# Moving the width-16 pooling window from GpSimd to the Vector engine, with its own scratch rows and completion semaphore

A Trainium2 kernel in raw Bass, reviewed for correctness before it was run.

## The reference

~~~python
import jax, jax.numpy as jnp
from jax import lax
import numpy as np
import math
D_MODEL = 1024
BATCH = 1
SEQ = 256
DEPTH = 1
CHUNK = 64
MEM_LEN = 256
FOX_HEADS = 8
FOX_HEAD_DIM = 64
FOX_WIDTH = FOX_HEADS * FOX_HEAD_DIM
POOL_WIDTH = D_MODEL - FOX_WIDTH
POOL_WINDOWS = (2, 4, 8, 16)
POOL_GROUPS = len(POOL_WINDOWS)
POOL_GROUP_DIM = POOL_WIDTH // POOL_GROUPS
IN_COLS = 3 * FOX_WIDTH + POOL_WIDTH + FOX_HEADS
MEM_HEADS = 4
MEM_HEAD_DIM = 128
MEM_WIDTH = MEM_HEADS * MEM_HEAD_DIM
D_FF = ((-(-8 * D_MODEL // 3) + 255) // 256) * 256
Q_BLOCK = 128
EPS = 1e-6
def rmsnorm(x, g):
    xf = x.astype(jnp.float32)
    y = xf * lax.rsqrt(jnp.mean(xf * xf, axis=-1, keepdims=True) + EPS)
    return (y * g.astype(jnp.float32)).astype(x.dtype)
def forgetting_attention(q, k, v, f_logit):
    c = jnp.cumsum(jax.nn.log_sigmoid(f_logit.astype(jnp.float32)), axis=-1)
    scale = FOX_HEAD_DIM ** -0.5
    S = q.shape[2]
    outs = []
    for start in range(0, S, Q_BLOCK):
        end = start + Q_BLOCK
        qb = q[:, :, start:end]
        kb = k[:, :, :end]
        vb = v[:, :, :end]
        s = jnp.einsum('bhqd,bhkd->bhqk', qb, kb, preferred_element_type=jnp.float32) * scale
        s = s + c[:, :, start:end, None] - c[:, :, None, :end]
        qpos = start + jnp.arange(Q_BLOCK)
        kpos = jnp.arange(end)
        s = jnp.where(kpos[None, :] <= qpos[:, None], s, -jnp.inf)
        p = jax.nn.softmax(s, axis=-1)
        outs.append(jnp.einsum('bhqk,bhkd->bhqd', p.astype(vb.dtype), vb))
    return jnp.concatenate(outs, axis=2)
def multiscale_pool(p, w_pool, pool_scale):
    B, S, _ = p.shape
    pf = p.astype(jnp.float32).reshape(B, S, POOL_GROUPS, POOL_GROUP_DIM)
    cs = jnp.concatenate([jnp.zeros((B, 1, POOL_GROUPS, POOL_GROUP_DIM), jnp.float32),
                          jnp.cumsum(pf, axis=1)], axis=1)
    t = jnp.arange(S)
    outs = []
    for g, w in enumerate(POOL_WINDOWS):
        csg = cs[:, :, g]
        lower = jnp.pad(csg, ((0, 0), (w - 1, 0), (0, 0)))[:, :S]
        cnt = jnp.minimum(t + 1, w).astype(jnp.float32)[None, :, None]
        mixed = (csg[:, 1:] - lower) / cnt - pf[:, :, g]
        outs.append(jnp.einsum('bsc,cd->bsd', mixed, w_pool[g].astype(jnp.float32)))
    y = jnp.concatenate(outs, axis=-1) * pool_scale.astype(jnp.float32)
    return y.astype(p.dtype)
def head_split(t, n_heads, head_dim):
    B, S, _ = t.shape
    return t.reshape(B, S, n_heads, head_dim)
def first_inputs(seed: int = 0) -> dict:
    key = jax.random.key(seed)
    ks = jax.random.split(key, 24)
    f32 = jnp.float32
    D = D_MODEL
    def nrm(k, shape, fan_in):
        return jax.random.normal(k, shape, f32) * (fan_in ** -0.5)
    def gain(k, shape):
        return 1.0 + 0.05 * jax.random.normal(k, shape, f32)
    return {
        "x": jax.random.normal(ks[0], (BATCH, SEQ, D), f32),
        "mem": jax.random.normal(ks[1], (BATCH, MEM_LEN, D), f32),
        "g_mix": gain(ks[2], (DEPTH, D)),
        "w_in": nrm(ks[3], (DEPTH, D, IN_COLS), D),
        "b_forget": 3.0 + 0.5 * jax.random.normal(ks[4], (DEPTH, FOX_HEADS), f32),
        "g_q_fox": gain(ks[5], (DEPTH, FOX_HEAD_DIM)),
        "g_k_fox": gain(ks[6], (DEPTH, FOX_HEAD_DIM)),
        "w_pool": nrm(ks[7], (DEPTH, POOL_GROUPS, POOL_GROUP_DIM, POOL_GROUP_DIM), POOL_GROUP_DIM),
        "pool_scale": gain(ks[8], (DEPTH, POOL_WIDTH)),
        "w_out": nrm(ks[9], (DEPTH, D, D), D),
        "g_mem_q": gain(ks[10], (DEPTH, D)),
        "g_mem_kv": gain(ks[11], (DEPTH, D)),
        "w_mem_q": nrm(ks[12], (DEPTH, D, MEM_WIDTH), D),
        "w_mem_kv": nrm(ks[13], (DEPTH, D, 2 * MEM_WIDTH), D),
        "g_q_mem": gain(ks[14], (DEPTH, MEM_HEAD_DIM)),
        "g_k_mem": gain(ks[15], (DEPTH, MEM_HEAD_DIM)),
        "w_mem_out": nrm(ks[16], (DEPTH, MEM_WIDTH, D), MEM_WIDTH),
        "g_ffn": gain(ks[17], (DEPTH, D)),
        "w_gate_up": nrm(ks[18], (DEPTH, D, 2 * D_FF), D),
        "w_down": nrm(ks[19], (DEPTH, D_FF, D), D_FF),
    }
def first_block(x, mem, g_mix, w_in, b_forget, g_q_fox, g_k_fox, w_pool, pool_scale, w_out,
              g_mem_q, g_mem_kv, w_mem_q, w_mem_kv, g_q_mem, g_k_mem, w_mem_out,
              g_ffn, w_gate_up, w_down):
    B, S, _ = x.shape
    h = x
    for l in range(DEPTH):
        xn = rmsnorm(h, g_mix[l])
        z = jnp.einsum('bsd,dc->bsc', xn, w_in[l])
        q = z[..., :FOX_WIDTH]
        k = z[..., FOX_WIDTH:2 * FOX_WIDTH]
        v = z[..., 2 * FOX_WIDTH:3 * FOX_WIDTH]
        p_in = z[..., 3 * FOX_WIDTH:3 * FOX_WIDTH + POOL_WIDTH]
        f_logit = z[..., 3 * FOX_WIDTH + POOL_WIDTH:] + b_forget[l]
        q = rmsnorm(head_split(q, FOX_HEADS, FOX_HEAD_DIM), g_q_fox[l]).transpose(0, 2, 1, 3)
        k = rmsnorm(head_split(k, FOX_HEADS, FOX_HEAD_DIM), g_k_fox[l]).transpose(0, 2, 1, 3)
        v = head_split(v, FOX_HEADS, FOX_HEAD_DIM).transpose(0, 2, 1, 3)
        fox = forgetting_attention(q, k, v, f_logit.transpose(0, 2, 1))
        fox = fox.transpose(0, 2, 1, 3).reshape(B, S, FOX_WIDTH)
        pool = multiscale_pool(p_in, w_pool[l], pool_scale[l])
        h = h + jnp.einsum('bsc,cd->bsd', jnp.concatenate([fox, pool], axis=-1), w_out[l])
        hn = rmsnorm(h, g_mem_q[l])
        mn = rmsnorm(mem, g_mem_kv[l])
        mq = rmsnorm(head_split(jnp.einsum('bsd,dc->bsc', hn, w_mem_q[l]), MEM_HEADS, MEM_HEAD_DIM), g_q_mem[l])
        mkv = jnp.einsum('bmd,dc->bmc', mn, w_mem_kv[l])
        mk = rmsnorm(head_split(mkv[..., :MEM_WIDTH], MEM_HEADS, MEM_HEAD_DIM), g_k_mem[l])
        mv = head_split(mkv[..., MEM_WIDTH:], MEM_HEADS, MEM_HEAD_DIM)
        sc = jnp.einsum('bshd,bmhd->bhsm', mq, mk, preferred_element_type=jnp.float32) * (MEM_HEAD_DIM ** -0.5)
        pm = jax.nn.softmax(sc, axis=-1).astype(mv.dtype)
        mo = jnp.einsum('bhsm,bmhd->bshd', pm, mv).reshape(B, S, MEM_WIDTH)
        h = h + jnp.einsum('bsc,cd->bsd', mo, w_mem_out[l])
        hn = rmsnorm(h, g_ffn[l])
        gu = jnp.einsum('bsd,df->bsf', hn, w_gate_up[l])
        act = jax.nn.silu(gu[..., :D_FF]) * gu[..., D_FF:]
        h = h + jnp.einsum('bsf,fd->bsd', act, w_down[l])
    return h
DEPTH_2 = 2
N_A_LAYERS = DEPTH_2 // 2
N_B_LAYERS = DEPTH_2 - N_A_LAYERS
HEAD_DIM = 64
N_HEADS = D_MODEL // (2 * HEAD_DIM)
D_FF_2 = 2816
CONV_WIDTH = 3
NORM_EPS = 1e-6
def rmsnorm_2(x, g):
    xf = x.astype(jnp.float32)
    y = xf * lax.rsqrt(jnp.mean(xf * xf, axis=-1, keepdims=True) + NORM_EPS)
    return (y * g.astype(jnp.float32)).astype(x.dtype)
def swiglu(x, w_gu, w_down):
    gate, up = jnp.split(x @ w_gu, 2, axis=-1)
    return (jax.nn.silu(gate) * up) @ w_down
def short_gated_conv(xn, w_in, conv_k, w_out):
    b_gate, c_gate, z = jnp.split(xn @ w_in, 3, axis=-1)
    u = c_gate * z
    rhs = conv_k[:, None, :].astype(u.dtype)
    conv = lax.conv_general_dilated(
        u, rhs, window_strides=(1,), padding=[(CONV_WIDTH - 1, 0)],
        dimension_numbers=('NWC', 'WIO', 'NWC'), feature_group_count=u.shape[-1])
    return (b_gate * conv) @ w_out
def alibi_slopes(n_heads):
    return 2.0 ** (-8.0 * jnp.arange(1, n_heads + 1, dtype=jnp.float32) / n_heads)
def shared_kv(h, kv_norm_g, w_kv):
    Bsz, S, _ = h.shape
    k_flat, v_flat = jnp.split(rmsnorm_2(h, kv_norm_g) @ w_kv, 2, axis=-1)
    k = k_flat.reshape(Bsz, S, N_HEADS, 2, HEAD_DIM)
    v = v_flat.reshape(Bsz, S, N_HEADS, 2 * HEAD_DIM)
    return k, v
def diff_attention(xn, k, v, w_q, lam_params, subln_g, w_o, lambda_init):
    Bsz, S, _ = xn.shape
    q = (xn @ w_q).reshape(Bsz, S, N_HEADS, 2, HEAD_DIM)
    lp = lam_params.astype(jnp.float32)
    lam = jnp.exp(jnp.sum(lp[0] * lp[1])) - jnp.exp(jnp.sum(lp[2] * lp[3])) + lambda_init
    scale = HEAD_DIM ** -0.5
    n_blocks = S // Q_BLOCK
    q_blocks = q.reshape(Bsz, n_blocks, Q_BLOCK, N_HEADS, 2, HEAD_DIM).swapaxes(0, 1)
    slopes = alibi_slopes(N_HEADS)
    kpos = jnp.arange(S)
    def one_block(args):
        q_blk, start = args
        qpos = start + jnp.arange(Q_BLOCK)
        dist = (qpos[:, None] - kpos[None, :]).astype(jnp.float32)
        s = jnp.einsum('bqhcd,bkhcd->bhcqk', q_blk, k,
                       preferred_element_type=jnp.float32) * scale
        s = s - slopes[None, :, None, None, None] * dist
        s = jnp.where(dist >= 0, s, -jnp.inf)
        p = jax.nn.softmax(s, axis=-1)
        a = p[:, :, 0] - lam * p[:, :, 1]
        return jnp.einsum('bhqk,bkhe->bqhe', a, v)
    o = lax.map(one_block, (q_blocks, jnp.arange(n_blocks) * Q_BLOCK))
    o = o.swapaxes(0, 1).reshape(Bsz, S, N_HEADS, 2 * HEAD_DIM).astype(jnp.float32)
    o = o * lax.rsqrt(jnp.mean(o * o, axis=-1, keepdims=True) + NORM_EPS)
    o = o * subln_g.astype(jnp.float32) * (1.0 - lambda_init)
    return o.reshape(Bsz, S, N_HEADS * 2 * HEAD_DIM).astype(xn.dtype) @ w_o
def second_inputs(seed: int = 0) -> dict:
    key = jax.random.key(seed)
    ks = jax.random.split(key, 16)
    D = D_MODEL
    nrm = lambda k, shape, fan_in: jax.random.normal(k, shape, jnp.float32) * fan_in ** -0.5
    x = jax.random.normal(ks[0], (BATCH, SEQ, D), jnp.float32)
    ffn_w_gu = nrm(ks[1], (DEPTH_2, 2, D, 2 * D_FF_2), D)
    ffn_w_down = nrm(ks[2], (DEPTH_2, 2, D_FF_2, D), D_FF_2)
    norm_g = 1.0 + 0.05 * jax.random.normal(ks[3], (DEPTH_2, 6, D), jnp.float32)
    conv_w_in = nrm(ks[4], (N_A_LAYERS, D, 3 * D), D)
    conv_k = nrm(ks[5], (N_A_LAYERS, CONV_WIDTH, D), CONV_WIDTH)
    conv_w_out = nrm(ks[6], (N_A_LAYERS, D, D), D)
    kv_norm_g = 1.0 + 0.05 * jax.random.normal(ks[7], (D,), jnp.float32)
    w_kv = nrm(ks[8], (D, 2 * D), D)
    attn_w_q = nrm(ks[9], (N_B_LAYERS, D, D), D)
    attn_lambda = 0.1 * jax.random.normal(ks[10], (N_B_LAYERS, 4, HEAD_DIM), jnp.float32)
    attn_subln_g = 1.0 + 0.05 * jax.random.normal(ks[11], (N_B_LAYERS, 2 * HEAD_DIM), jnp.float32)
    attn_w_o = nrm(ks[12], (N_B_LAYERS, D, D), D)
    return {"x": x, "ffn_w_gu": ffn_w_gu, "ffn_w_down": ffn_w_down, "norm_g": norm_g,
            "conv_w_in": conv_w_in, "conv_k": conv_k, "conv_w_out": conv_w_out,
            "kv_norm_g": kv_norm_g, "w_kv": w_kv, "attn_w_q": attn_w_q,
            "attn_lambda": attn_lambda, "attn_subln_g": attn_subln_g, "attn_w_o": attn_w_o}
def second_block(x, ffn_w_gu, ffn_w_down, norm_g, conv_w_in, conv_k, conv_w_out,
              kv_norm_g, w_kv, attn_w_q, attn_lambda, attn_subln_g, attn_w_o):
    h = x
    k = v = None
    for l in range(DEPTH_2):
        g = norm_g[l]
        if l == N_A_LAYERS:
            k, v = shared_kv(h, kv_norm_g, w_kv)
        h = h + 0.5 * rmsnorm_2(swiglu(rmsnorm_2(h, g[0]), ffn_w_gu[l, 0], ffn_w_down[l, 0]), g[1])
        xn = rmsnorm_2(h, g[2])
        if l < N_A_LAYERS:
            mix = short_gated_conv(xn, conv_w_in[l], conv_k[l], conv_w_out[l])
        else:
            j = l - N_A_LAYERS
            lambda_init = 0.8 - 0.6 * math.exp(-0.3 * l)
            mix = diff_attention(xn, k, v, attn_w_q[j], attn_lambda[j],
                                 attn_subln_g[j], attn_w_o[j], lambda_init)
        h = h + rmsnorm_2(mix, g[3])
        h = h + 0.5 * rmsnorm_2(swiglu(rmsnorm_2(h, g[4]), ffn_w_gu[l, 1], ffn_w_down[l, 1]), g[5])
    return h
def setup_inputs(seed=0):
    out = dict(first_inputs(seed))
    for name, value in second_inputs(seed + 1).items():
        if name != "x":
            out[name + "_2"] = value
    return out
def reference(
    x, mem, g_mix, w_in, b_forget, g_q_fox, g_k_fox, w_pool, pool_scale, w_out, g_mem_q,
    g_mem_kv, w_mem_q, w_mem_kv, g_q_mem, g_k_mem, w_mem_out, g_ffn, w_gate_up, w_down,
    ffn_w_gu_2, ffn_w_down_2, norm_g_2, conv_w_in_2, conv_k_2, conv_w_out_2, kv_norm_g_2,
    w_kv_2, attn_w_q_2, attn_lambda_2, attn_subln_g_2, attn_w_o_2,
):
    x = first_block(
        x, mem, g_mix, w_in, b_forget, g_q_fox, g_k_fox, w_pool, pool_scale, w_out, g_mem_q,
        g_mem_kv, w_mem_q, w_mem_kv, g_q_mem, g_k_mem, w_mem_out, g_ffn, w_gate_up, w_down,
    )
    return second_block(
        x, ffn_w_gu_2, ffn_w_down_2, norm_g_2, conv_w_in_2, conv_k_2, conv_w_out_2, kv_norm_g_2,
        w_kv_2, attn_w_q_2, attn_lambda_2, attn_subln_g_2, attn_w_o_2,
    )
_drawn_inputs = setup_inputs
def setup_inputs(seed=0):
    import zlib
    import numpy as np
    out = dict(_drawn_inputs(seed))
    spreads = {}
    factors = {'g_q_fox': 3.135,
     'g_k_fox': 3.151,
     'g_mem_q': 6.713,
     'g_mem_kv': 4.337,
     'g_q_mem': 6.553,
     'g_k_mem': 6.325,
     'g_ffn': 5.26,
     'kv_norm_g_2': 28.392,
     'attn_subln_g_2': 39.512,
     'norm_g_2': 6.601,
     'attn_lambda_2': 8.0}
    for name, (base, spread) in spreads.items():
        noise = np.random.default_rng([zlib.crc32(name.encode()), seed]).standard_normal(out[name].shape)
        drawn = base * np.exp(spread * noise) if base else spread * noise
        out[name] = __import__('jax').numpy.asarray(drawn.astype(out[name].dtype))
    for name, factor in factors.items():
        out[name] = (out[name] * factor).astype(out[name].dtype)
    return out
~~~

## The kernel before

This version passed the check below.

Parts that the change does not touch are left out, as marked.

~~~python
import math
from contextlib import ExitStack
import numpy as np
import concourse.bass as bass
from concourse import mybir
F32 = mybir.dt.float32
F32R = mybir.dt.float32r
ALU = mybir.AluOpType
ACT = mybir.ActivationFunctionType
AX = mybir.AxisListType
P = 128
S = 256
TOKS = S // P
D = 1024
KD = D // P
HALF = 512
FOX_H, FOX_DH = 8, 64
MEM_H, MEM_DH = 4, 128
DIFF_H, DIFF_DH = 8, 64
FF = 2816
FJ = FF // 256
WINDOWS = (2, 4, 8, 16)
EPS = 1e-6
NEG = -1.0e37
RING = 3
UNIT = 2048
U_IN, U_MEMKV, U_OUT, U_MQ, U_MO = 0, 8, 12, 16, 18
U_FFN = (20, 53, 102, 135, 184)
U_CIN, U_COUT = 86, 98
U_K, U_Q0, U_V0, U_Q1, U_V1, U_O = 168, 172, 174, 176, 178, 180
UNITS = 217
XT_ORDER = [("x", 8), ("mq", 8), ("mo", 4), ("ffn0", 8), ("ffn1", 8), ("cin", 8),
            ("cout", 8), ("ffn2", 8), ("ffn3", 8), ("ffn4", 8)]
XT = {}
TD = {}
# ... lines 36 to 43 left out
CHUNKS = dict(XT_ORDER)
ST = {n: i for i, n in enumerate(["h0", "mem", "h1", "h2", "h3", "y0", "h4", "y1", "h5", "y2", "h6", "y3",
                                  "h7", "y4", "h8", "y5"])}
MEAN = {n: 4.0 if n in ("y0", "y2", "y3", "y5") else 1.0 for n in ST}
H_UP = {n: i for i, n in enumerate(["mq", "ffn0", "ffn1", "cin", "ffn2", "ffn3", "q", "ffn4", "out"])}
# ... lines 49 to 51 left out
G_MIX, G_MEMKV, G_MEMQ, G_FFN, G_KV, G_POOL, G_SUB, G_QF, G_KF, G_QM, G_KM = (
    120, 128, 136, 144, 152, 160, 164, 165, 166, 167, 168)
G_ROWS2 = 49
G_ONE = 169
def n2(layer, i):
    return G_N2 + (layer * 6 + i) * KD
def build(nc, a, out):
    lambda_init = 0.8 - 0.6 * math.exp(-0.3)
    SUB_M = 1.0 / (1.0 - lambda_init) ** 2
    slopes = [2.0 ** (-8.0 * (h + 1) / DIFF_H) for h in range(DIFF_H)]
    ctx = ExitStack()
    with ctx:
        def sb(name, shape, dt=F32):
            return ctx.enter_context(nc.sbuf_tensor(name, shape, dt))
        def sem(name):
            return ctx.enter_context(nc.semaphore(name))
# ... lines 68 to 74 left out
        Z = sb("Z", [P, TOKS, 4 * HALF])
        QT = sb("QT", [P, 8, S])
        KT = sb("KT", [P, 8, S])
        VD = sb("VD", [P, TOKS, D])
# ... lines 79 to 98 left out
        CK = 64 + FOX_H
        SQ = tmp[:, :, :].rearrange("p t c -> p (t c)")
        sel = tmp[0:CK, :, :].rearrange("p t (h c) -> p (t h) c", c=P)
        selr = [t[0:CK, :].rearrange("p (h c) -> p h c", c=P) for t in (ahi, alo)]
        slopeI = [t[:, :].rearrange("p (h c) -> p h c", c=P) for t in (ahi, alo)]
        cnt16 = sb("cnt16", [P, 4, 16])
        wpool = sb("wpool", [P, 4, P])
        wf = sb("wf", [P, KD, FOX_H])
# ... lines 107 to 111 left out
        SS = sb("row_squares", [P, len(ST), TOKS, 2])
        SV = sb("row_var", [P, len(ST), TOKS])
        RS = sb("row_rstd", [P, len(ST), TOKS])
        HS = sb("head_squares", [P, 5, 16])
        HV = sb("head_var", [P, 5, 16])
        HR = sb("head_rstd", [P, 5, 16])
# ... lines 118 to 124 left out
        lsum = sb("exp_sum", [P, 32])
        epsl = sb("eps_sum2", [P, 16])
        linv = sb("exp_inv", [P, 32])
        scores = [work[:, 384 * i:384 * i + 384] for i in range(4)]
        probs = [work[:, 1536 + 384 * i:1920 + 384 * i] for i in range(4)]
        pT = [work[:, 3072 + 512 * i:3584 + 512 * i] for i in range(2)]
        gate = work[:, 0:512].rearrange("p (t c) -> p t c", t=2)
        actn = work[:, 512:1024].rearrange("p (t c) -> p t c", t=2)
        uT = work[:, 1024:1024 + 4 * (S + 2)].rearrange("p (k t) -> p k t", k=4)
        convx = QT
        qz_g = [QT[:, :, :].rearrange("p (c m) t -> p m c t", m=2),
                Z[:, :, 0:D].rearrange("p m (c t) -> p m c t", c=4)]
        mprobs = [work[:, 512 * i:512 * i + 512] for i in range(4)]
        PAD = 8
        pool_rows = Z[:, :, 0:2 * (PAD + S)].rearrange("p t (g c) -> p t g c", g=2)
        poolT = [pool_rows[:, g // 2, g % 2, :] for g in range(4)]
        kt_hi = KT[:, 4:8, :].rearrange("p c t -> p (c t)")
        win = [kt_hi[:, (PAD + S) * i:(PAD + S) * (i + 1)] for i in range(2)]
        wmean = kt_hi[:, 2 * (PAD + S):2 * (PAD + S) + S]
        mixT = gpost[:, :].rearrange("p (g t) -> p g t", g=4)
        osq = Z[:, :, 2 * HALF:3 * HALF]
        conv_places = [Z[:, :, 0:512], Z[:, :, 512:1024], Z[:, :, 1024:1536], Z[:, :, 1536:2048],
                       nat[:, :, 0:512], nat[:, :, 512:1024]]
        k_nat = [Z[:, :, 0:512], Z[:, :, 512:1024]]
        q_nat = [Z[:, :, 1024:1536], Z[:, :, 1536:2048]]
        B = [ctx.enter_context(nc.psum_tensor(f"B{i}", [P, HALF], F32)) for i in range(6)]
        T = [ctx.enter_context(nc.psum_tensor(f"T{i}", [P, HALF], F32)) for i in range(2)]
        PAIR = [(B[0], B[1]), (B[2], B[3]), (B[4], B[5])]
        TURN = [T[0], T[1], B[4], B[5]]
        TURN_LATE = [T[0], T[1], B[2], B[3]]
        def turn_banks(name):
            return TURN_LATE if name == "ffn4" else TURN
        GU = PAIR[2]
        FILL = PAIR[1]
        OUTP = (PAIR[1], PAIR[0])
        AO = (PAIR[0], PAIR[2])
        w_loaded = [sem(f"w_loaded{s}") for s in range(RING)]
# ... lines 162 to 169 left out
        mix_t, mix_hi, mix_lo = sem("fox_out_turned"), sem("fox_T_hi_written"), sem("fox_T_lo_written")
        pool_hi, pool_lo = sem("pool_T_hi_written"), sem("pool_T_lo_written")
        fill_tok0 = sem("fill_group_tok0_done")
        t_done, xt_hi, xt_lo = sem("chunk_turned"), sem("xt_hi_written"), sem("xt_lo_written")
        ssq, rstd = sem("row_squares_summed"), sem("row_rstd_ready")
        h_up = sem("h_part_updated")
        tok0_done = sem("sum_tok0_half_done")
        mq_tok0 = sem("memory_queries_tok0_done")
        ev_a, ev_d = sem("group_evacuated_tok0"), sem("group_evacuated_tok1")
        hn_sq, hn_sum, hn_r, hn_x = sem("head_squared"), sem("head_summed"), sem("head_rstd"), sem("head_normed")
        ht, ht_a, ht_d = sem("heads_turned"), sem("heads_T_bank0_out"), sem("heads_T_bank1_out")
        wf_hi_s, wf_lo_s = sem("wf_hi_written"), sem("wf_lo_written")
        f_done, f_raw, f_out = sem("f_product"), sem("f_product_out"), sem("f_logit_out")
        f_act, f_log = sem("f_exp_ln"), sem("f_log_ready")
        c_done, c_out, c_hi = sem("cumsum_done"), sem("cumsum_out"), sem("cumsum_hi_written")
        logf_0, sel_ok = sem("log_f_zeroed"), sem("selectors_ready")
        pt_done, pt_out = sem("pool_turned"), sem("pool_T_out")
        mixed_ok, py_done = sem("pool_mixed"), sem("pool_product")
        at_s, at_m, at_x, at_e, at_r, at_c, at_v = (sem("scores_done"), sem("scores_masked"), sem("row_max_ready"),
                                                    sem("exp_done"), sem("probs_turned"), sem("probs_T_out"),
                                                    sem("values_done"))
        at_o, at_a = sem("attention_out"), sem("diff_probs_ready")
        pads_ok = sem("pool_pads_zero")
        alibi_ok = sem("alibi_ready")
        eps_l = sem("eps_sum2_ready")
        kv_t, kv_hi, kv_lo = sem("kv_chunks_turned"), sem("kv_T_hi_written"), sem("kv_T_lo_written")
        q_t, q_hi, q_lo = sem("q_chunks_turned"), sem("q_T_hi_written"), sem("q_T_lo_written")
        ao_t, ao_hi, ao_lo = sem("head_pair_turned"), sem("head_pair_T_hi_written"), sem("head_pair_T_lo_written")
        qz_ok = sem("query_halves_zeroed")
        lam_ok = sem("lambda_ready")
        gate_ok, act_ok, act_t, act_hi, act_lo = (sem("gate_ready"), sem("act_ready"), sem("act_turned"),
                                                  sem("act_hi_written"), sem("act_lo_written"))
        conv_p, conv_t, conv_u, conv_c, conv_x = (sem("conv_product_ready"), sem("conv_turned"), sem("conv_u_out"),
                                                  sem("conv_taps_summed"), sem("conv_x_ready"))
        dve_step, pool_step = sem("dve_step"), sem("pool_step")
        out_done = sem("out_written")
        block = ctx.enter_context(nc.Block())
        M_S, M_X, M_E, M_R = FOX_H, 2 * FOX_H, 2 * FOX_H, FOX_H
        D_S, D_X, D_E, D_R = M_S + MEM_H, M_X + MEM_H, M_E + 2 * MEM_H, M_R + MEM_H
        HT_QF, HT_KF, HT_KM, HT_QM, HT_KD, HT_QD = 0, 1, 2, 3, 4, 6
        FEED_U, FEED_B = (1, 2, 5, 6), (3, 4, 7, 8)
        EV_IN, EV_MEMKV, EV_CIN, EV_K, EV_Q0, EV_V0, EV_Q1, EV_V1 = 0, 4, 6, 12, 14, 15, 16, 17
        EV_P = EV_IN + 3
        SLOTS = ((2, 3), (3, 2), (3, 3), (3, 2), (3, 2), (3, 3), (3, 2), (3, 2))
        HN_D = 5
        FILL_Q, FILL_V = ((3, 3), (3, 4)), ((2, 3), (3, 3), (2, 2), (1, 0))
        @block.sync
        def _(sp):
            def load(u, slot, parts):
                if not (isinstance(u, int) and u < RING):
                    sp.wait_ge(w_lo, u - RING + 1)
                for dst, src in parts:
                    sp.dma_start(dst, src).then_inc(w_loaded[slot], 16)
            def k_unit(u, w, k0, col):
                v = w.rearrange("(k p) f -> p k f", p=P)
# ... lines 225 to 245 left out
            def k_groups(u0, w, cols):
                for g, col in enumerate(cols):
                    k_unit(u0 + 2 * g, w, 0, col)
                    k_unit(u0 + 2 * g + 1, w, 4, col)
            k_groups(U_IN, a["w_in"][0], (0, 512, 1024, 1536))
            k_groups(U_MEMKV, a["w_mem_kv"][0], (0, 512))
            for n, (k0, col) in enumerate(((4, 0), (4, 512), (0, 0), (0, 512))):
                k_unit(U_OUT + n, a["w_out"][0], k0, col)
            k_groups(U_MQ, a["w_mem_q"][0], (0,))
# ... lines 255 to 266 left out
            k_groups(U_V1, a["w_kv_2"], (1536,))
            for n, (k0, col) in enumerate(((0, 0), (0, 512), (4, 0), (4, 512))):
                k_unit(U_O + n, a["attn_w_o_2"][0], k0, col)
            ffn(U_FFN[4], a["ffn_w_gu_2"][1, 1], a["ffn_w_down_2"][1, 1])
# ... lines 271 to 277 left out
        def _(pool):
            steps = [0]
            def link(ins):
                steps[0] += 1
                ins.then_inc(pool_step, 1)
# ... lines 283 to 298 left out
            pool.memset(mhalf[:, :], -0.5).then_inc(pool_step, 1)
            steps[0] += 1
            pool.wait_ge(pool_step, steps[0])
            with nc.allow_non_contiguous_dma(reason="8 columns of w_in"):
                pool.dma_start(wf[:, :, :], a["w_in"][0].rearrange("(k p) f -> p k f", p=P)[:, :, 2048:2056])\
                    .then_inc(in_small, 16)
            pool.dma_start(bf[:, :], a["b_forget"][0].partition_broadcast(P)).then_inc(in_small, 16)
            pool.dma_start(wpool[:, :, :], a["w_pool"][0].rearrange("g c d -> c g d")).then_inc(in_small, 16)
            pool.dma_start(lamp[:, :, :], a["attn_lambda_2"][0].partition_broadcast(P)).then_inc(in_small, 16)
            for dst, name in ((tri, "c_tri"), (foxmask, "c_mask"), (dist, "c_dist"), (sel, "c_sel"), (cnt16, "c_cnt")):
                full = (slice(None),) * len(dst.shape)
                pool.dma_start(dst[full], a[name][full]).then_inc(in_const, 16)
            def post_gain(b, layer, i):
                pool.wait_ge(*((h_up, 4 * (3 + b - 1) + 4) if b else (py_done, 1)))
                pool.dma_start(gpost[:, :], a["norm_g_2"][layer, i].partition_broadcast(P)).then_inc(post_in, 16)
            def windows():
                pool.wait_ge(pt_out, 2)
                pool.wait_ge(pads_ok, 3)
                for g, w in enumerate(WINDOWS):
                    src = poolT[g]
                    for level in range(g + 1):
                        d = 1 << level
                        dst = win[level % 2]
                        link(pool.tensor_tensor(dst[:, PAD:PAD + S], src[:, PAD:PAD + S], src[:, PAD - d:PAD + S - d],
                                                ALU.add))
                        src = dst
                    link(pool.tensor_scalar(wmean, src[:, PAD:PAD + S], 1.0 / w, 0.0, ALU.mult, ALU.add))
                    link(pool.tensor_tensor(wmean[:, 0:16], src[:, PAD:PAD + 16], cnt16[:, g, :], ALU.mult))
                    pool.tensor_tensor(mixT[:, g, :], wmean, poolT[g][:, PAD:PAD + S], ALU.subtract)\
                        .then_inc(mixed_ok, 1)
                    pool.wait_ge(mixed_ok, g + 1)
            def rsqrt(dst, var, src, scale, eps, done):
                link(pool.tensor_scalar(var, src, scale, eps, ALU.mult, ALU.add))
                pool.tensor_tensor(dst, var, mhalf[:, 0:dst.shape[1]], ALU.pow).then_inc(done, 1)
            def row_stat(name):
                s = ST[name]
                for t in range(TOKS):
                    pool.wait_ge(ssq, 4 * s + 2 * t + 2)
                    v = SV[:, s, t:t + 1]
                    link(pool.tensor_scalar(v, SS[:, s, t, 0:1], SS[:, s, t, 1:2], MEAN[name] * EPS, ALU.add, ALU.add))
                    pool.tensor_tensor(RS[:, s, t:t + 1], v, mhalf[:, 0:1], ALU.pow).then_inc(rstd, 1)
            def head_stat(n, count, dh, m=1.0):
# ... lines 341 to 349 left out
            pool.wait_ge(ht, 2 * HT_KF + 2)
            pool.memset(pool_rows[:, :, :, 0:PAD], 0.0).then_inc(pads_ok, 1)
            windows()
            head_stat(2, TOKS * MEM_H, MEM_DH)
            row_stat("h1")
            for t in range(TOKS):
                c = slice(t * MEM_H, t * MEM_H + MEM_H)
                pool.wait_ge(hn_sum, 3 + t + 1)
                link(pool.tensor_scalar(HV[:, 3, c], HS[:, 3, c], 1.0 / MEM_DH, EPS, ALU.mult, ALU.add))
                link(pool.tensor_tensor(HV[:, 3, c], HV[:, 3, c], mhalf[:, 0:MEM_H], ALU.pow))
                pool.tensor_tensor(HR[:, 3, c], HV[:, 3, c], RS[:, ST["h1"], t:t + 1].to_broadcast([P, MEM_H]),
                                   ALU.mult).then_inc(hn_r, 1)
# ... lines 362 to 366 left out
            row_stat("h4")
            for n, g in enumerate((2, 4)):
                pool.wait_ge(ev_a, EV_CIN + g + 1)
                pool.wait_ge(ev_d, EV_CIN + g + 1)
# ... lines 371 to 397 left out
            for p in range(4):
# ... lines 399 to 402 left out
                link(pool.tensor_tensor(e, l0, l0, ALU.mult))
                pool.tensor_scalar(epsl[:, c], epsl[:, c], SUB_M * EPS, 0.0, ALU.mult, ALU.add).then_inc(eps_l, 1)
                pool.wait_ge(hn_sum, HN_D + p + 1)
                pool.tensor_tensor(HR[:, 4, c], HV[:, 4, c], mhalf[:, 0:4], ALU.pow).then_inc(hn_r, 1)
# ... lines 407 to 411 left out
        def _(act):
# ... lines 413 to 450 left out
            def turned(name, gain_cols, u0, squares=lambda t: None, k0=0):
# ... lines 452 to 455 left out
                squares(1)
            def evac(e, u_last, dst, pair, stat):
                act.wait_ge(w_used, u_last + 1)
                act.wait_ge(rstd, 2 * ST[stat] + 1)
                act.activation(dst, pair[0][:, :], ACT.Copy, scale=RS[:, ST[stat], 0:1]).then_inc(ev_a, 1)
            def head_square(n, src, e):
                act.wait_ge(ev_a, e + 1)
# ... lines 463 to 465 left out
                act.activation(SQ[:, :].rearrange("p (t c) -> p t c", t=2), src, ACT.Square).then_inc(hn_sq, 1)
            def heads_out(n, dst, gain_col=None, scale=1.0, bank=T[0]):
                act.wait_ge(ht, 2 * n + 1)
                g = scale if gain_col is None else gains[:, gain_col:gain_col + 1]
# ... lines 470 to 478 left out
            def mem_squares(t):
                tok_squares("mem", lambda t, half: nat[:, t, half * HALF:half * HALF + HALF], t, [(in_mem[t], 16)] * 2)
            def fill_evac(g, dst, stat):
                act.wait_ge(fill_tok0, g + 1)
                act.wait_ge(rstd, 2 * ST[stat] + 1)
                act.activation(dst, FILL[0][:, :], ACT.Copy, scale=RS[:, ST[stat], 0:1]).then_inc(ev_a, 1)
            def fox_queries_out():
                act.wait_ge(ht, 2 * HT_QF + 1)
# ... lines 487 to 546 left out
            for i in range(FOX_H):
# ... lines 548 to 557 left out
                elif i == 2:
# ... lines 559 to 561 left out
                    act.activation(pool_rows[:, 0, :, PAD:PAD + S], T[1][:, :].rearrange("p (c t) -> p c t", c=2), ACT.Copy)\
                        .then_inc(pt_out, 1)
                elif i == 3:
                    mem_squares(1)
# ... lines 566 to 655 left out
                with act.Fori(1 if kv else 0, FJ - 2) as i:
                    step(i)
                step(FJ - 2, True)
                act_out(FJ - 1, last_hi)
                if kv:
                    kv_round_hi(3)
                split_at(u0 + 34)
            ffn(0, "h2", "ffn0", G_FFN)
            ffn(1, "h3", "ffn1", n2(0, 0))
            sum_squares("y0", "cin", U_FFN[1] + 32)
            turned("cin", lambda k: n2(0, 2) + k, U_CIN, lambda t: h_squares("h4", "cin", t))
            def conv_evac(g):
                evac(EV_CIN + g, U_CIN + 2 * g + 1, conv_places[g][:, 0, :], PAIR[g % 3], "h4")
            def conv_u_out(p):
                act.wait_ge(conv_t, FEED_U[p])
                if p >= 2:
                    act.wait_ge(conv_c, p - 1)
                else:
                    act.wait_ge(pads_ok, 4)
                u = T[p % 2][:, :].rearrange("p (k t) -> p k t", k=2)
                act.activation(uT[:, 2 * p % 4:2 * p % 4 + 2, 2:2 + S], u, ACT.Copy)
                for k in (2 * p, 2 * p + 1):
                    ins = act.activation(convx[:, k, :], u[:, k % 2, :], ACT.Copy,
                                         scale=gains[:, G_CONV + 16 + k:G_CONV + 17 + k])
                ins.then_inc(conv_u, 1)
            def conv_hi(p):
                act.wait_ge(conv_x, p + 1)
                act.wait_ge(w_used, U_CIN + 11 if p < 2 else U_CIN + 12)
                act.activation(xhi[:, 2 * p:2 * p + 2, :], convx[:, 2 * p:2 * p + 2, :], ACT.Copy).then_inc(xt_hi, 2)
            split_at(U_CIN + 3)
            conv_evac(0)
            for g in (1, 2, 3):
                split_at(U_CIN + 2 * g + 2, U_CIN + 2 * g + 3)
                if g == 3:
                    conv_u_out(0)
                conv_evac(g)
            split_at(U_CIN + 10)
# ... lines 693 to 792 left out
        def _(dve):
            steps = [0]
            def link(ins):
                steps[0] += 1
                ins.then_inc(dve_step, 1)
# ... lines 798 to 806 left out
            def turned_lo(name, gain_cols, t, k0=0, k1=KD):
                for k in range(k0, min(k1, CHUNKS[name])):
# ... lines 809 to 812 left out
                    dve.scalar_tensor_tensor(out=xlo[:, k, x], in0=turn_banks(name)[k // 2][:, (k % 2) * P:(k % 2) * P + P],
                                             scalar=gains[:, g:g + 1], in1=xhi[:, k, x].bitcast(F32),
                                             op0=ALU.mult, op1=ALU.subtract).then_inc(xt_lo, 1)
            def turned(name, gain_cols, u0, update=lambda t: None, late_split=None):
                update(0)
# ... lines 818 to 825 left out
                split_at(u0 + 2)
            def evac(e, u_last, dst, pair, stat):
                dve.wait_ge(w_used, u_last + 1)
                dve.wait_ge(rstd, 2 * ST[stat] + 2)
                dve.tensor_scalar(dst, pair[1][:, :], RS[:, ST[stat], 1:2], None, ALU.mult).then_inc(ev_d, 1)
            def head_sum(n, heads, dh):
                dve.wait_ge(hn_sq, n + 1)
                dve.tensor_reduce(HS[:, n, 0:TOKS * heads], SQ[:, :].rearrange("p (h d) -> p h d", d=dh), AX.X, ALU.add)\
                    .then_inc(hn_sum, 1)
            def head_scale(n, x, heads, dh):
                dve.wait_ge(hn_r, n + 1)
                v = x.rearrange("p t (h d) -> p t h d", d=dh)
                for t in range(TOKS):
                    r = HR[:, n, t * heads:(t + 1) * heads].unsqueeze(2).to_broadcast([P, heads, dh])
                    dve.tensor_tensor(v[:, t], v[:, t], r, ALU.mult).then_inc(hn_x, 1)
            def heads_out(n, dst, gain_col=None, scale=1.0, bank=T[1]):
                dve.wait_ge(ht, 2 * n + 2)
                g = scale if gain_col is None else gains[:, gain_col:gain_col + 1]
                dve.tensor_scalar(dst, bank[:, :].rearrange("p (c t) -> p c t", c=2), g, None, ALU.mult)\
                    .then_inc(ht_d, 1)
            def h_update(reader, u_last, t, pairs=PAIR):
                for half in range(2):
                    dve.wait_ge(*((w_used, u_last + 1) if t else (tok0_done, 2 * H_UP[reader] + half + 1)))
                    part = h[:, t, half * HALF:half * HALF + HALF]
                    dve.tensor_tensor(part, part, pairs[half][t][:, :], ALU.add).then_inc(h_up, 1)
            def post_update(b, stat, reader, t, pairs=PAIR):
                if t == 0:
# ... lines 853 to 855 left out
                for half in range(2):
                    c = slice(half * HALF, half * HALF + HALF)
                    dve.wait_ge(ssq, 4 * ST[stat] + 2 * t + half + 1)
                    ins = dve.tensor_tensor(tmp[:, half, :], pairs[half][t][:, :], gpost[:, c], ALU.mult)
                link(ins)
                dve.wait_ge(rstd, 2 * ST[stat] + t + 1)
                for half in range(2):
                    c = slice(half * HALF, half * HALF + HALF)
                    dve.scalar_tensor_tensor(out=h[:, t, c], in0=tmp[:, half, :], scalar=RS[:, ST[stat], t:t + 1],
                                             in1=h[:, t, c], op0=ALU.mult, op1=ALU.add).then_inc(h_up, 1)
            dve.memset(win[0], 0.0).then_inc(pads_ok, 1)
            dve.memset(win[1], 0.0).then_inc(pads_ok, 1)
            dve.memset(gains[:, G_ONE:G_ONE + 1], 1.0).then_inc(gain_ok, 1)
            dve.memset(qz_g[0][FOX_DH:P, 0], 0.0).then_inc(qz_ok, 1)
            dve.memset(qz_g[0][0:FOX_DH, 1], 0.0).then_inc(qz_ok, 1)
            dve.wait_ge(gain_T, 1)
            dve.tensor_copy(gains[:, G_MIX:G_MIX + 8], T[0][:, 0:8]).then_inc(gain_ok, 1)
            dve.wait_ge(gain_ok, 2)
            def mem_round_lo(r):
                t, k0 = r // 2, 4 * (r % 2)
                dve.wait_ge(mem_hi, 4 * r + 4)
                for j in range(4):
                    g, x = G_MEMKV + k0 + j, slice(t * P, t * P + P)
                    dve.scalar_tensor_tensor(out=ylo[:, k0 + j, x], in0=T[1][:, j * P:j * P + P],
                                             scalar=gains[:, g:g + 1], in1=yhi[:, k0 + j, x].bitcast(F32),
                                             op0=ALU.mult, op1=ALU.subtract).then_inc(mem_lo, 1)
            def fill_evac(unit, dst, stat):
                dve.wait_ge(w_used, unit + 1)
                dve.wait_ge(rstd, 2 * ST[stat] + 2)
                dve.tensor_scalar(dst, FILL[1][:, :], RS[:, ST[stat], 1:2], None, ALU.mult).then_inc(ev_d, 1)
            def row_max(i, src):
                for t, c0, c1 in ((0, 0, 128), (1, 128, 384)):
                    col = 2 * i + t
                    dve.tensor_reduce(nmax[:, col:col + 1], src[:, c0:c1], AX.X, ALU.max, negate=True)\
                        .then_inc(at_x, 1)
            def fox_max(i):
                dve.wait_ge(at_s, i + 1)
                if i >= 4:
                    dve.wait_ge(at_e, 2 * (i - 3))
                for t, c0, c1 in ((0, 0, 128), (1, 128, 384)):
                    dve.scalar_tensor_tensor(out=scores[i % 4][:, c0:c1], in0=B[i % 2][:, c0:c1],
                                             scalar=cn[:, t, i:i + 1], in1=foxmask[:, c0:c1], op0=ALU.add,
                                             op1=ALU.add).then_inc(at_m, 1)
                dve.wait_ge(at_m, 2 * i + 2)
                row_max(i, scores[i % 4])
            split_at(0)
            turned("x", lambda k: G_MIX + k, U_IN, late_split="between")
            dve.wait_ge(gain_T, 2)
            dve.tensor_copy(gains[:, 0:G_ROWS1], T[0][:, 0:G_ROWS1]).then_inc(gain_ok, 1)
# ... lines 905 to 909 left out
            dve.wait_ge(wf_hi_s, 1)
            dve.tensor_tensor(wflo[:, :, :], wf[:, :, :], wfhi[:, :, :].bitcast(F32), ALU.subtract).then_inc(wf_lo_s, 1)
            split_at(3)
            evac(EV_IN, 1, Z[:, 1, 0:512], PAIR[0], "h0")
            head_sum(0, FOX_H, FOX_DH)
            for i in range(2):
                link(dve.tensor_tensor(work[:, 64 * i:64 * i + DIFF_DH], lamp[:, 2 * i, :], lamp[:, 2 * i + 1, :], ALU.mult))
                dve.reduce_sum(lam4[:, i:i + 1], work[:, 64 * i:64 * i + DIFF_DH], AX.X).then_inc(lam_ok, 1)
            split_at(4)
# ... lines 919 to 921 left out
            for t in range(TOKS):
                dve.scalar_tensor_tensor(out=f2[:, t, :], in0=T[1][:, 8 * t:8 * t + 8], scalar=RS[:, ST["h0"], t:t + 1],
                                         in1=bf[:, :], op0=ALU.mult, op1=ALU.add).then_inc(f_out, 1)
            dve.wait_ge(f_out, 2)
            dve.scalar_tensor_tensor(out=fl[:, 1, :], in0=fl[:, 0, :], scalar=-1.0, in1=fl[:, 0, :], op0=ALU.mult,
# ... lines 927 to 929 left out
            dve.scalar_tensor_tensor(out=lam4[:, 0:1], in0=lam4[:, 3:4], scalar=-lambda_init, in1=lam4[:, 2:3],
                                     op0=ALU.add, op1=ALU.subtract).then_inc(lam_ok, 1)
            dve.wait_ge(f_act, 2)
            dve.wait_ge(logf_0, 1)
            for c in (0, 64):
                dve.scalar_tensor_tensor(out=logf[:, :, c:c + FOX_H], in0=f2, scalar=0.0,
                                         in1=fl[:, 3, :].rearrange("p (t c) -> p t c", t=2), op0=ALU.min,
                                         op1=ALU.subtract).then_inc(f_log, 1)
            evac(EV_IN + 1, 3, Z[:, 1, 512:1024], PAIR[1], "h0")
            dve.wait_ge(ht, 2 * HT_QF + 2)
# ... lines 940 to 952 left out
            low = slice(64, CK)
            dve.tensor_tensor(cT[low, :], B[3][low, 0:S], cT[low, :].bitcast(F32), ALU.subtract).then_inc(c_out, 1)
            evac(EV_IN + 2, 5, Z[:, 1, 1536:2048], PAIR[2], "h0")
            heads_out(HT_KF, KT[:, 2:4, :], G_KF)
# ... lines 957 to 961 left out
            for i in range(FOX_H):
                if i == 0:
                    mem_round_lo(1)
                elif i == 1:
                    mem_round_lo(3)
                if i + 2 < FOX_H:
                    fox_max(i + 2)
                if i == 0:
                    mem_round_lo(2)
                elif i == 1:
                    fill_evac(U_IN + 7, Z[:, 1, 1024:1536], "h0")
                    split_at(9)
                elif i == 2:
                    split_at(10)
                elif i == 3:
                    split_at(11)
                    dve.wait_ge(pt_done, 2)
                    dve.tensor_copy(pool_rows[:, 1, :, PAD:PAD + S], T[1][:, :].rearrange("p (c t) -> p c t", c=2))\
                        .then_inc(pt_out, 1)
                elif i == 4:
                    fill_evac(U_MEMKV + 1, nat[:, 1, HALF:D], "mem")
                elif i == 5:
                    split_at(12)
                    head_sum(2, MEM_H, MEM_DH)
                elif i == 6:
                    split_at(13)
                    dve.wait_ge(pool_hi, 4)
                    for g in range(4):
                        dve.scalar_tensor_tensor(out=xlo[:, 4 + g, :], in0=B[g // 2][:, g % 2 * S:g % 2 * S + S],
                                                 scalar=gains[:, G_POOL + g:G_POOL + g + 1],
                                                 in1=xhi[:, 4 + g, :].bitcast(F32), op0=ALU.mult, op1=ALU.subtract)\
                            .then_inc(pool_lo, 1)
            fill_evac(U_MEMKV + 3, memV[:, 1, :], "mem")
            def values_out(e0, count, v0, heads, dh):
                dve.wait_ge(at_e, e0 + count)
                link(dve.reciprocal(linv[:, 0:count], lsum[:, 0:count]))
                dve.wait_ge(at_v, v0 + heads)
                r = linv[:, 0:count].rearrange("p (h t) -> p t h", t=2)
                for t in range(TOKS):
# ... lines 1001 to 1006 left out
            for t in range(TOKS):
                dve.wait_ge(mix_hi, t + 1)
                dve.tensor_tensor(xlo[:, 0:4, t * P:t * P + P], T[t][:, :].rearrange("p (k c) -> p k c", k=4),
                                  xhi[:, 0:4, t * P:t * P + P].bitcast(F32), ALU.subtract).then_inc(mix_lo, 1)
            heads_out(HT_KM, memKT[:, 2:4, :], G_KM, bank=B[5])
            split_at(15, 16)
# ... lines 1013 to 1018 left out
            for t in range(TOKS):
                c = slice(t * MEM_H, t * MEM_H + MEM_H)
                dve.wait_ge(hn_sq, 3 + t + 1)
                dve.tensor_reduce(HS[:, 3, c], SQ[:, t * HALF:t * HALF + HALF].rearrange("p (h d) -> p h d", d=MEM_DH),
                                  AX.X, ALU.add).then_inc(hn_sum, 1)
                dve.wait_ge(hn_r, 3 + t + 1)
                dve.tensor_tensor(Z[:, t, 0:HALF].rearrange("p (h d) -> p h d", d=MEM_DH),
# ... lines 1026 to 1048 left out
            def ffn(f, stat, reader, gain, update=lambda t: None, late_split=None, kv=False):
# ... lines 1050 to 1058 left out
                def act_out(j, hi=ahi[:, :], lo=alo[:, :]):
                    dve.wait_ge(act_hi, FJ * f + j + 1)
                    dve.tensor_tensor(lo, T[0][:, :], hi.bitcast(F32), ALU.subtract).then_inc(act_lo, 1)
                split_at(u0 + 3)
                dve.wait_ge(rstd, 2 * ST[stat] + 2)
# ... lines 1064 to 1117 left out
            for g in (1, 2, 3):
                split_at(U_CIN + 2 * g + 2, U_CIN + 2 * g + 3)
                if g == 1:
                    dve.memset(uT[:, :, 0:2], 0.0).then_inc(pads_ok, 1)
                if g == 3:
                    conv_taps(0)
# ... lines 1124 to 1179 left out
            def combine(i):
# ... lines 1181 to 1186 left out
                for t, c0, c1 in ((0, 0, 128), (1, 128, 384)):
                    dve.scalar_tensor_tensor(out=p0[:, c0:c1], in0=p1[:, c0:c1],
                                             scalar=linv[:, 4 * i + t:4 * i + t + 1], in1=p0[:, c0:c1],
                                             op0=ALU.mult, op1=ALU.add).then_inc(at_a, 1)
            def o_sum(p):
                c = slice(4 * p, 4 * p + 4)
# ... lines 1193 to 1196 left out
                dve.scalar_tensor_tensor(out=HV[:, 4, c], in0=HS[:, 4, c], scalar=SUB_M / (2 * DIFF_DH),
                                         in1=epsl[:, c], op0=ALU.mult, op1=ALU.add).then_inc(hn_sum, 1)
            def o_norm(p):
                dve.wait_ge(hn_r, HN_D + p + 1)
# ... lines 1201 to 1204 left out
            def heads_lo(p):
                dve.wait_ge(ao_hi, p + 1)
                x = slice(2 * p, 2 * p + 2)
                dve.scalar_tensor_tensor(out=xlo[:, x, :], in0=T[1][:, :].rearrange("p (c t) -> p c t", c=2),
                                         scalar=gains[:, G_SUB:G_SUB + 1], in1=xhi[:, x, :].bitcast(F32),
                                         op0=ALU.mult, op1=ALU.subtract).then_inc(ao_lo, 1)
            def diff_max(m):
                if m < 2 * DIFF_H:
# ... lines 1213 to 1255 left out
        def _(pe):
# ... lines 1257 to 1425 left out
                ins = pe.matmul(B[3][0:CK, 0:S], logf[:, j, :], tri[:, j, :], start=j == 0, stop=j == 1)
            ins.then_inc(c_done, 1)
            k_unit(U_IN + 5, PAIR[2], 4)
            pe.wait_ge(hn_x, 4)
            pe.wait_ge(mem_lo, 4)
            heads_turn(HT_KF, Z[:, :, 512:1024])
            fill(0, 3)
            pe.wait_ge(c_out, 2)
            pe.wait_ge(sel_ok, 2)
            evacuated(EV_IN)
            t_free_heads(HT_KF)
            fox_scores(0)
            fill(3, 5)
            fox_scores(1)
            fill(5, 6)
            done = 6
            for i in range(FOX_H):
                if i == 7:
                    pe.wait_ge(mixed_ok, 4)
                    pe.wait_ge(in_small, 64)
                    pe.wait_ge(at_m, 16)
                    for g in range(4):
                        ins = pe.matmul(B[g // 2][:, g % 2 * S:g % 2 * S + S], wpool[:, g, :], mixT[:, g, :], start=True,
                                        stop=True)
                    ins.then_inc(py_done, 1)
                n0, n1 = SLOTS[i]
                fill(done, done + n0)
                pe.wait_ge(at_e, 2 * i + 2)
                if i:
                    pe.wait_ge(at_c, i)
                causal_turn(i, probs[i % 4], at_r, T[0])
                if i == 0 or i == 1:
                    mem_round(2 * i + 1)
                if i == 2:
                    pe.wait_ge(mem_lo, 16)
                    evacuated(EV_P)
                    pool_turn(0)
                if i == 3:
                    pe.wait_ge(pt_out, 1)
                    pool_turn(1)
                if i + 2 < FOX_H:
# ... lines 1467 to 1853 left out
_INS = ["x", "mem", "g_mix", "w_in", "b_forget", "g_q_fox", "g_k_fox", "w_pool", "pool_scale", "w_out", "g_mem_q",
# ... lines 1855 to 1876 left out
def kernel(**inputs):
# ... lines 1878 to 1881 left out
    for name, value in [(n, inputs[n]) for n in _INS] + list(constants().items()):
        v = np.ascontiguousarray(value)
        arrays[f"in_{name}"] = v
        args[name] = nc.dram_tensor(f"in_{name}", v.shape, mybir.dt.from_np(v.dtype), kind="ExternalInput").ap()
    out = nc.dram_tensor("out_0", (1, S, D), F32, kind="ExternalOutput").ap()
# ... lines 1887 to 1890 left out
~~~

## The change

The multiscale pool computes four causal moving averages on GpSimd, and the widest one (four doubling adds) is the longest. The change leaves the 2, 4 and 8 windows on GpSimd and gives the 16 window to the Vector engine, in the slot of head 4 in the forgetting-attention loop. It ping-pongs in two new 264-column rows in the dead key columns of `Z`, whose pads are zeroed after the pool rows are copied out. It writes `mixT[:, 3]` and signals `mixed16_ok`, which the pool product now waits for beside three counts of `mixed_ok`.

~~~diff
--- before.py
+++ after.py
@@ -139,8 +139,9 @@
         pool_rows = Z[:, :, 0:2 * (PAD + S)].rearrange("p t (g c) -> p t g c", g=2)
         poolT = [pool_rows[:, g // 2, g % 2, :] for g in range(4)]
         kt_hi = KT[:, 4:8, :].rearrange("p c t -> p (c t)")
         win = [kt_hi[:, (PAD + S) * i:(PAD + S) * (i + 1)] for i in range(2)]
+        win16 = [Z[:, i, 2 * (PAD + S):3 * (PAD + S)] for i in range(2)]
         wmean = kt_hi[:, 2 * (PAD + S):2 * (PAD + S) + S]
         mixT = gpost[:, :].rearrange("p (g t) -> p g t", g=4)
         osq = Z[:, :, 2 * HALF:3 * HALF]
         conv_places = [Z[:, :, 0:512], Z[:, :, 512:1024], Z[:, :, 1024:1536], Z[:, :, 1536:2048],
@@ -184,8 +185,9 @@
         c_done, c_out, c_hi = sem("cumsum_done"), sem("cumsum_out"), sem("cumsum_hi_written")
         logf_0, sel_ok = sem("log_f_zeroed"), sem("selectors_ready")
         pt_done, pt_out = sem("pool_turned"), sem("pool_T_out")
         mixed_ok, py_done = sem("pool_mixed"), sem("pool_product")
+        mixed16_ok = sem("widest_window_mixed")
         at_s, at_m, at_x, at_e, at_r, at_c, at_v = (sem("scores_done"), sem("scores_masked"), sem("row_max_ready"),
                                                     sem("exp_done"), sem("probs_turned"), sem("probs_T_out"),
                                                     sem("values_done"))
         at_o, at_a = sem("attention_out"), sem("diff_probs_ready")
@@ -313,9 +315,9 @@
                 pool.dma_start(gpost[:, :], a["norm_g_2"][layer, i].partition_broadcast(P)).then_inc(post_in, 16)
             def windows():
                 pool.wait_ge(pt_out, 2)
                 pool.wait_ge(pads_ok, 3)
-                for g, w in enumerate(WINDOWS):
+                for g, w in enumerate(WINDOWS[:3]):
                     src = poolT[g]
                     for level in range(g + 1):
                         d = 1 << level
                         dst = win[level % 2]
@@ -670,9 +672,9 @@
                 act.wait_ge(conv_t, FEED_U[p])
                 if p >= 2:
                     act.wait_ge(conv_c, p - 1)
                 else:
-                    act.wait_ge(pads_ok, 4)
+                    act.wait_ge(pads_ok, 6)
                 u = T[p % 2][:, :].rearrange("p (k t) -> p k t", k=2)
                 act.activation(uT[:, 2 * p % 4:2 * p % 4 + 2, 2:2 + S], u, ACT.Copy)
                 for k in (2 * p, 2 * p + 1):
                     ins = act.activation(convx[:, k, :], u[:, k % 2, :], ACT.Copy,
@@ -882,8 +884,20 @@
             def fill_evac(unit, dst, stat):
                 dve.wait_ge(w_used, unit + 1)
                 dve.wait_ge(rstd, 2 * ST[stat] + 2)
                 dve.tensor_scalar(dst, FILL[1][:, :], RS[:, ST[stat], 1:2], None, ALU.mult).then_inc(ev_d, 1)
+            def widest_window():
+                src = poolT[3]
+                for level in range(4):
+                    d = 1 << level
+                    dst = win16[level % 2]
+                    link(dve.tensor_tensor(dst[:, PAD:PAD + S], src[:, PAD:PAD + S], src[:, PAD - d:PAD + S - d], ALU.add))
+                    src = dst
+                dve.scalar_tensor_tensor(out=mixT[:, 3, 16:S], in0=src[:, PAD + 16:PAD + S], scalar=1.0 / WINDOWS[3],
+                                         in1=poolT[3][:, PAD + 16:PAD + S], op0=ALU.mult, op1=ALU.subtract)
+                link(dve.tensor_tensor(src[:, PAD:PAD + 16], src[:, PAD:PAD + 16], cnt16[:, 3, :], ALU.mult))
+                dve.tensor_tensor(mixT[:, 3, 0:16], src[:, PAD:PAD + 16], poolT[3][:, PAD:PAD + 16], ALU.subtract)\
+                    .then_inc(mixed16_ok, 1)
             def row_max(i, src):
                 for t, c0, c1 in ((0, 0, 128), (1, 128, 384)):
                     col = 2 * i + t
                     dve.tensor_reduce(nmax[:, col:col + 1], src[:, c0:c1], AX.X, ALU.max, negate=True)\
@@ -977,9 +991,14 @@
                     split_at(11)
                     dve.wait_ge(pt_done, 2)
                     dve.tensor_copy(pool_rows[:, 1, :, PAD:PAD + S], T[1][:, :].rearrange("p (c t) -> p c t", c=2))\
                         .then_inc(pt_out, 1)
+                    for w in win16:
+                        dve.memset(w[:, 0:PAD], 0.0).then_inc(pads_ok, 1)
                 elif i == 4:
+                    dve.wait_ge(pt_out, 2)
+                    dve.wait_ge(pads_ok, 5)
+                    widest_window()
                     fill_evac(U_MEMKV + 1, nat[:, 1, HALF:D], "mem")
                 elif i == 5:
                     split_at(12)
                     head_sum(2, MEM_H, MEM_DH)
@@ -1440,9 +1459,10 @@
             fill(5, 6)
             done = 6
             for i in range(FOX_H):
                 if i == 7:
-                    pe.wait_ge(mixed_ok, 4)
+                    pe.wait_ge(mixed_ok, 3)
+                    pe.wait_ge(mixed16_ok, 1)
                     pe.wait_ge(in_small, 64)
                     pe.wait_ge(at_m, 16)
                     for g in range(4):
                         ins = pe.matmul(B[g // 2][:, g % 2 * S:g % 2 * S + S], wpool[:, g, :], mixT[:, g, :], start=True,
~~~

## The check

The check is the build for the chip, then a run in the instruction-level simulator with its race detector on. The run must end, and the outputs must be finite and agree with the reference within bounds. The ways it can end:

A. it passes
B. a data race: two accesses to the same memory (SBUF, PSUM or DRAM) that nothing orders, a PSUM bank conflict among them
C. a semaphore race: a wait that different increments can meet, or an increment or clear that is not ordered with a wait and can change what the wait sees
D. deadlock or hang: instructions wait on each other for ever, whether the build finds the cycle, the simulator stops, or the run times out
E. NaN or inf turns up in an output or on the way
F. wrong values: finite, but they differ from the reference by more than the check allows
G. a read of memory that was never written or still holds another tile's data, or an access out of bounds
H. the build refuses the kernel: no space, an operand or instruction that the hardware rules do not allow, or a check of the builder such as low-precision accumulation
I. the chip stops the program with an error

## The review, before the run

**Scratch `win16` = `Z[:, i, 528:792]`.**
- `pool_rows` ends at column 2·(8+256) = 528, so the two do not overlap. Values start at 1536 and the pool input at 1024.
- The columns held the natural keys. The last visible reader is PE's `heads_turn(HT_KF, Z[:, :, 512:1024])`. DVE has already passed `heads_out(HT_KF, KT[:, 2:4, :], G_KF)`, which waits `ht >= 4`. Safe, as far as the shown code goes.

**Arithmetic.**
- Levels use d = 1, 2, 4, 8 with PAD = 8, so `PAD - d` never goes below 0.
- Destinations alternate 0, 1, 0, 1, so the final sum is in `win16[1]`.
- Columns 16 and up take sum/16 − x. The first 16 take sum·`cnt16` − x. This matches the old result.
- Each level goes through `link`. The unlinked `scalar_tensor_tensor` reads columns the following multiply does not write. The last increment, `mixed16_ok`, follows it on the same queue and covers it.

**`mixT` (alias of `gpost`).** GpSimd writes groups 0–2 and DVE group 3, which are disjoint. PE waits `mixed_ok` 3 and `mixed16_ok` 1. The `gpost` reload waits `py_done`. Safe.

**`cnt16`.** DVE already uses `foxmask` from the same `in_const` batch, and `at_s` orders it after the constants. Probably safe, though the wait itself is not shown.

**Deadlock.** DVE at i = 4 waits `pt_out` 2 and `pads_ok` 5. The latter needs GpSimd's pad memset. `fill_evac(U_MEMKV + 1, ...)` in the same slot already needs GpSimd's `mem` statistics, so no evident cycle is added.

**`pads_ok`, the place that deserves least trust.** Its increments are now:
1. two from DVE, `win[0]` and `win[1]`, at the start;
2. one from GpSimd, `pool.memset(pool_rows[:, :, :, 0:PAD], 0.0)`;
3. two from DVE, the `win16` pads at i = 3;
4. one from DVE, the `uT` pads.

The total is 6. ACT's wait for 6 and DVE's wait for 5 each need every increment issued up to then, so they are unambiguous.

GpSimd's own wait in `windows()` is still `pool.wait_ge(pads_ok, 3)`. Before the change only three increments could exist at that point, so 3 meant "both `win` rows and my own pad memset". Now DVE can raise the count to 3 or 4 with the `win16` memsets alone, while GpSimd's memset is outstanding.

Nothing orders GpSimd's memset before them. DVE's i = 3 path runs `wait_ge(pt_done, 2)`, tensor_copy, two memsets. `pt_done` comes from PE, whose waits before it, ACT's `pt_out` among them, do not need GpSimd's memset. The preceding `pool.wait_ge(pt_out, 2)` does not help, because DVE issues the new memsets right after that very increment.

The overlap is realistic. `head_stat(2, ...)` needs memory keys scaled by the `mem` row statistics. So `row_stat("mem")` must stand in the hidden lines before the pad memset. It waits for ACT's `mem_squares(1)`, also at i = 3. The GpSimd memset and the DVE memsets therefore fall close together in time.

If the DVE pair wins, the wait passes on the wrong increments. GpSimd's first add reads `src[:, PAD - d:PAD + S - d]`, pads included, with no completed wait on its own memset. Even if GpSimd wins in one run, the same wait can be met by different increments. The author gave `mixed16_ok` its own semaphore but did not do so for the new pads.

A separate semaphore for the `win16` pads would close this. So would having DVE wait for `pads_ok` 3 before its memsets.

If the checker follows only the order that happened, this could instead show as a data race on the pads, or pass.

**Engine rules.** All operands are fp32 in SBUF with the same start partition and legal shapes.

Chances: A 17%, B 14%, C 61%, D 2%, E 1%, F 2%, G 2%, H 1%, I 0%.

Forecast: C.

## The result

The version failed with a semaphore race.

~~~text
SemaphoreRace: Pool (I-635) waits for semaphore $170 pool_pads_zero >= 3, which can be met by Pool (I-632) (incremented it to 3) and also by DVE (I-2339) (incremented it to 4), DVE (I-2340) (incremented it to 5): on hardware the wait may pass after either.
~~~

## The repair

A later version passed the same check. Against the failing version:

~~~diff
--- before.py
+++ after.py
@@ -180,19 +180,19 @@
         hn_sq, hn_sum, hn_r, hn_x = sem("head_squared"), sem("head_summed"), sem("head_rstd"), sem("head_normed")
         ht, ht_a, ht_d = sem("heads_turned"), sem("heads_T_bank0_out"), sem("heads_T_bank1_out")
         wf_hi_s, wf_lo_s = sem("wf_hi_written"), sem("wf_lo_written")
         f_done, f_raw, f_out = sem("f_product"), sem("f_product_out"), sem("f_logit_out")
         f_act, f_log = sem("f_exp_ln"), sem("f_log_ready")
         c_done, c_out, c_hi = sem("cumsum_done"), sem("cumsum_out"), sem("cumsum_hi_written")
         logf_0, sel_ok = sem("log_f_zeroed"), sem("selectors_ready")
         pt_done, pt_out = sem("pool_turned"), sem("pool_T_out")
         mixed_ok, py_done = sem("pool_mixed"), sem("pool_product")
-        mixed16_ok = sem("widest_window_mixed")
+        mixed16_ok, pads16_ok = sem("widest_window_mixed"), sem("widest_window_pads_zero")
         at_s, at_m, at_x, at_e, at_r, at_c, at_v = (sem("scores_done"), sem("scores_masked"), sem("row_max_ready"),
                                                     sem("exp_done"), sem("probs_turned"), sem("probs_T_out"),
                                                     sem("values_done"))
         at_o, at_a = sem("attention_out"), sem("diff_probs_ready")
         pads_ok = sem("pool_pads_zero")
         alibi_ok = sem("alibi_ready")
         eps_l = sem("eps_sum2_ready")
         kv_t, kv_hi, kv_lo = sem("kv_chunks_turned"), sem("kv_T_hi_written"), sem("kv_T_lo_written")
         q_t, q_hi, q_lo = sem("q_chunks_turned"), sem("q_T_hi_written"), sem("q_T_lo_written")
@@ -667,19 +667,19 @@
             sum_squares("y0", "cin", U_FFN[1] + 32)
             turned("cin", lambda k: n2(0, 2) + k, U_CIN, lambda t: h_squares("h4", "cin", t))
             def conv_evac(g):
                 evac(EV_CIN + g, U_CIN + 2 * g + 1, conv_places[g][:, 0, :], PAIR[g % 3], "h4")
             def conv_u_out(p):
                 act.wait_ge(conv_t, FEED_U[p])
                 if p >= 2:
                     act.wait_ge(conv_c, p - 1)
                 else:
-                    act.wait_ge(pads_ok, 6)
+                    act.wait_ge(pads_ok, 4)
                 u = T[p % 2][:, :].rearrange("p (k t) -> p k t", k=2)
                 act.activation(uT[:, 2 * p % 4:2 * p % 4 + 2, 2:2 + S], u, ACT.Copy)
                 for k in (2 * p, 2 * p + 1):
                     ins = act.activation(convx[:, k, :], u[:, k % 2, :], ACT.Copy,
                                          scale=gains[:, G_CONV + 16 + k:G_CONV + 17 + k])
                 ins.then_inc(conv_u, 1)
             def conv_hi(p):
                 act.wait_ge(conv_x, p + 1)
                 act.wait_ge(w_used, U_CIN + 11 if p < 2 else U_CIN + 12)
@@ -987,22 +987,23 @@
                     split_at(9)
                 elif i == 2:
                     split_at(10)
                 elif i == 3:
                     split_at(11)
                     dve.wait_ge(pt_done, 2)
                     dve.tensor_copy(pool_rows[:, 1, :, PAD:PAD + S], T[1][:, :].rearrange("p (c t) -> p c t", c=2))\
                         .then_inc(pt_out, 1)
                     for w in win16:
-                        dve.memset(w[:, 0:PAD], 0.0).then_inc(pads_ok, 1)
+                        dve.memset(w[:, 0:PAD], 0.0).then_inc(pads16_ok, 1)
                 elif i == 4:
                     dve.wait_ge(pt_out, 2)
-                    dve.wait_ge(pads_ok, 5)
+                    dve.wait_ge(pads_ok, 3)
+                    dve.wait_ge(pads16_ok, 2)
                     widest_window()
                     fill_evac(U_MEMKV + 1, nat[:, 1, HALF:D], "mem")
                 elif i == 5:
                     split_at(12)
                     head_sum(2, MEM_H, MEM_DH)
                 elif i == 6:
                     split_at(13)
                     dve.wait_ge(pool_hi, 4)
                     for g in range(4):
~~~

## Which parts matter

Each of these was run through the same check:

- only the part of the repair at lines 189 to 189 (from `mixed16_ok = sem("widest_window_mixed")`) of the failing version: failed with a semaphore race, as before
- only the part of the repair at lines 676 to 676 (from `act.wait_ge(pads_ok, 6)`) of the failing version: failed with a semaphore race, as before
- the repair without its part at lines 676 to 676 (from `act.wait_ge(pads_ok, 6)`) of the failing version: deadlocked ("DeadlockException: Deadlock detected! / simulate(): machine quiescent with 20 timeline(s) still parked — deadlock: /   core 0 I-1481: parked on SemWait { wait: SyncWait { sync_type: semaphore, id: 171, ant_name: Some("pool_pads_zero"), wait_mode: sem_ge_imm, wait_value: Some(6), wait_reg: None }, receive_overhead_ns: 8 }")
- the repair without its part at lines 996 to 999 (from `dve.memset(w[:, 0:PAD], 0.0).then_inc(pads_ok, 1)`) of the failing version: failed with a semaphore race, as before

## Why

**The fault.** `pads_ok` counts increments from two engines, and the change put two new ones where an older wait can see them. The new lines are in the DVE's `i == 3` branch: `for w in win16:` with `dve.memset(w[:, 0:PAD], 0.0).then_inc(pads_ok, 1)`. The wait that suffers was not edited: `pool.wait_ge(pads_ok, 3)` in `windows()`.

**The count before the change.**
- The DVE's memsets of `win[0]` and `win[1]` give 2.
- GpSimd's `pool.memset(pool_rows[:, :, :, 0:PAD], 0.0).then_inc(pads_ok, 1)` gives the third.
- The fourth is the DVE's `uT` memset, much later. That version passed.

So a value of 3 could only mean both `win` rows and the pool pads.

**The count after the change.** The two `win16` memsets can also follow the first two increments. On the DVE they come after `dve.wait_ge(pt_done, 2)` and a copy. No shown line makes them wait for GpSimd's memset or for GpSimd's wait. `pool.wait_ge(pt_out, 2)` in `windows()` does not help, since the DVE issues the memsets right behind the copy that raises `pt_out`.

A value of 3 can therefore be two `win` rows plus one `win16` pad, with the pool pads still outstanding.

**The message.** It fits this count. In the run, Pool (I-632) raised the semaphore to 3, and DVE (I-2339) and (I-2340) raised it to 4 and 5. These match GpSimd's pad memset and the two `win16` memsets. The simulated order was the harmless one. The detector objected because the other increments could also meet the wait, and no shown line forces that order. It does not list the `uT` increment.

**The repair.**
- The `win16` memsets now raise `pads16_ok`, so the first three increments of `pads_ok` are again the only ones that can meet GpSimd's wait.
- The DVE replaces its wait for 5 by `dve.wait_ge(pads_ok, 3)` and `dve.wait_ge(pads16_ok, 2)`. The first covers the pool-row pads that `widest_window()` reads and GpSimd wrote; the second covers its own scratch pads.
- This removes the ambiguity rather than hiding it.

**What the runs of parts show.**
- The part at 996 to 999 is the cure: without it the race remains.
- The declaration at 189 alone changes nothing; it only supplies the new semaphore.
- The part at 676 alone does not help, but it must accompany the cure. Without it the run deadlocks on a wait for 6. In code order, ACT's wait stands in `conv_u_out`, first called at `g == 3`. The DVE's last increment is the `uT` memset at `g == 1`, and it brings the count to 4. ACT waits for two increments that no longer exist. It is a count that falls short, not a cycle.

All three parts belong to the repair.

**Not settled.** The part at 996 to 999 was run as one piece, so the moved memsets and the changed DVE waits were not tested apart. The other cure named in the review, a DVE wait for `pads_ok` 3 before its memsets, was not run.

## On a chip

The tool says the wait may pass on hardware after either increment, so it can pass while GpSimd's own pad memset is unfinished. Harm from that is not shown: the code has GpSimd reading pads on the partitions where it wrote them, the Trainium skill's "GPSIMD Engine Reference" reports stale reads for partitions that a different Q7 core wrote (it does not say that a read by the same core is safe without a wait), and the DVE's wait for 5 still covered every pad. This rests on that page and the code; no chip run is shown.

## The review in hindsight

The review chose C and named the very wait. The deciding step was to list all six increments of `pads_ok` and then go back to the wait the diff had not touched: "DVE can raise the count to 3 or 4 with the `win16` memsets alone, while GpSimd's memset is outstanding." It also closed the tempting exit by noting that the new memsets follow the very `pt_out` increment GpSimd waits for.

Its first proposed cure, a separate semaphore, is what the repair did.

Two points were left open. It said that having DVE wait for `pads_ok` 3 before its memsets would also close this; that was not run. It also left open whether the detector judges only the order that happened. The message settles it: GpSimd's increment did come third, and the wait was still refused.

## What to carry to other kernels

When a change adds increments to a semaphore that already exists, list every wait on it, including those outside the diff, and ask whether the new increments can reach an old threshold in place of the ones it meant. Raising a later threshold, as was done here from 4 to 6, does nothing for a lower wait on another engine. Give a new producer its own semaphore, and when increments move away, lower the waits that counted them, or they may never pass, and check which of those waits now also need a wait on the new semaphore.
